# A change to a kernel

A Trainium2 kernel in Tile. Each change is traced through the code before it is run; then its result is given, and at the end why.

## The inputs

From the reference program:

~~~python
D_MODEL = 2048
BATCH = 1
SEQ = 256
DEPTH = 1
N_META = 16
POOL_WIDTH = D_MODEL // 2
POOL_WINDOWS = (2, 4, 8, 16)
N_POOL_GROUPS = len(POOL_WINDOWS)
POOL_GROUP_DIM = POOL_WIDTH // N_POOL_GROUPS
CONV_WIDTH = D_MODEL // 2
CONV_KERNEL = 31
D_FF = 4 * D_MODEL
IN_COLS = POOL_WIDTH + 2 * CONV_WIDTH + 2 * D_MODEL
RMS_EPS = 1e-6
LN_EPS = 1e-5
kernel_name = "hybrid_pool_conformer_gated_block"
_drawn_inputs = setup_inputs
def setup_inputs(seed: int = 0) -> dict:
    key = jax.random.key(seed)
    ks = jax.random.split(key, 24)
    f32 = jnp.float32
    n = lambda k, shape, s: jax.random.normal(k, shape, f32) * s
    gain = lambda k, shape: 1.0 + 0.05 * jax.random.normal(k, shape, f32)
    return {
        "x": jax.random.normal(ks[0], (BATCH, SEQ, D_MODEL), f32),
        "meta": n(ks[1], (N_META, D_MODEL), 1.0),
        "g_pre_mix": gain(ks[2], (DEPTH, D_MODEL)),
        "w_in": n(ks[3], (DEPTH, D_MODEL, IN_COLS), D_MODEL ** -0.5),
        "w_pool_grp": n(ks[4], (DEPTH, N_POOL_GROUPS, POOL_GROUP_DIM, POOL_GROUP_DIM), POOL_GROUP_DIM ** -0.5),
        "pool_scale": gain(ks[5], (DEPTH, POOL_WIDTH)),
        "w_pool_out": n(ks[6], (DEPTH, POOL_WIDTH, D_MODEL), POOL_WIDTH ** -0.5),
        "w_dw": n(ks[7], (DEPTH, CONV_KERNEL, CONV_WIDTH), CONV_KERNEL ** -0.5),
        "b_dw": n(ks[8], (DEPTH, CONV_WIDTH), 0.02),
        "conv_ln_g": gain(ks[9], (DEPTH, CONV_WIDTH)),
        "conv_ln_b": n(ks[10], (DEPTH, CONV_WIDTH), 0.02),
        "w_conv_out": n(ks[11], (DEPTH, CONV_WIDTH, D_MODEL), CONV_WIDTH ** -0.5),
        "w_o": n(ks[12], (DEPTH, D_MODEL, D_MODEL), D_MODEL ** -0.5),
        "g_post_mix": gain(ks[13], (DEPTH, D_MODEL)),
        "g_pre_mlp": gain(ks[14], (DEPTH, D_MODEL)),
        "w_up": n(ks[15], (DEPTH, D_MODEL, D_FF), D_MODEL ** -0.5),
        "w_down": n(ks[16], (DEPTH, D_FF, D_MODEL), D_FF ** -0.5),
        "g_post_mlp": gain(ks[17], (DEPTH, D_MODEL)),
    }
def setup_inputs(seed=0):
    import zlib
    import numpy as np
    out = dict(_drawn_inputs(seed))
    spreads = {}
    factors = {'b_dw': 3.682, 'conv_ln_b': 6.905}
    for name, (base, spread) in spreads.items():
        noise = np.random.default_rng([zlib.crc32(name.encode()), seed]).standard_normal(out[name].shape)
        drawn = base * np.exp(spread * noise) if base else spread * noise
        out[name] = __import__('jax').numpy.asarray(drawn.astype(out[name].dtype))
    for name, factor in factors.items():
        out[name] = (out[name] * factor).astype(out[name].dtype)
    return out
~~~

## The kernel

This version passes the check below. Parts that the changes do not touch are left out, as marked.

~~~python
from contextlib import ExitStack
import concourse.bass as bass
import concourse.tile as tile
from concourse import mybir
from concourse.masks import make_identity
from concourse._compat import with_exitstack
F32 = mybir.dt.float32
F32R = mybir.dt.float32r
AF = mybir.ActivationFunctionType
ALU = mybir.AluOpType
PSUM = bass.MemoryType.PSUM
P = 128
CK = 4
CW = 512
RMS_EPS = 1e-6
LN_EPS = 1e-5
class Plan:
# ... lines 18 to 23 left out
    def add(self, engine, cost, f, reads=(), writes=(), late=0.0):
        i = len(self.work)
        before = set()
        for b in reads:
            if b in self.writer:
                before.add(self.writer[b])
        for b in writes:
            before.update(self.readers.get(b, ()))
            if b in self.writer:
                before.add(self.writer[b])
        for b in reads:
            self.readers.setdefault(b, []).append(i)
        for b in writes:
            self.writer[b] = i
            self.readers[b] = []
        before.discard(i)
        self.work.append((engine, cost, f, sorted(before), late))
    def order(self):
        n = len(self.work)
        after = [[] for _ in range(n)]
        for i, (_, _, _, before, _) in enumerate(self.work):
# ... lines 45 to 47 left out
        for i, (engine, cost, _, _, _) in enumerate(self.work):
# ... lines 49 to 51 left out
        for i in reversed(range(n)):
            _, cost, _, _, late = self.work[i]
# ... lines 54 to 62 left out
        for _ in range(n):
# ... lines 64 to 72 left out
            e, cost, _, _, late = self.work[best]
# ... lines 74 to 80 left out
        return sorted(range(n), key=lambda i: (start[i], i))
    def emit(self):
        for i in self.order():
            self.work[i][2]()
@with_exitstack
def hybrid_block(ctx: ExitStack, tc: tile.TileContext, ins: dict, out: bass.AP):
# ... lines 87 to 89 left out
    T, D = x.shape
    M = meta.shape[0]
    L = M + T
    NT = T // P
    KD = D // P
    w_in = ins["w_in"][0]
    w_grp = ins["w_pool_grp"][0]
    NG, GD, _ = w_grp.shape
    w_pool_out = ins["w_pool_out"][0]
    w_conv_out = ins["w_conv_out"][0]
    w_o = ins["w_o"][0]
# ... lines 101 to 103 left out
    TAPS, CC = w_dw.shape
# ... lines 105 to 110 left out
    const = ctx.enter_context(tc.tile_pool(name="const", bufs=1))
    big = ctx.enter_context(tc.tile_pool(name="big", bufs=1))
    raws = ctx.enter_context(tc.tile_pool(name="raws", bufs=3))
    parts = ctx.enter_context(tc.tile_pool(name="parts", bufs=1))
    tmp = ctx.enter_context(tc.tile_pool(name="tmp", bufs=2))
    psA = ctx.enter_context(tc.tile_pool(name="psA", bufs=6, space=PSUM))
    psB = ctx.enter_context(tc.tile_pool(name="psB", bufs=2, space=PSUM))
    def f32(ap):
        return ap.bitcast(F32)
    def acc_tile(name):
        return psA.tile([P, CW], F32, tag="acc", name=name)
    def misc_tile(name):
        return psB.tile([P, CW], F32, tag="misc", name=name)
    ctx.enter_context(tc.manual_schedule())
    pending = []
    late = []
# ... lines 127 to 129 left out
    def flush(n=0):
        while len(late) > n:
            late.pop(0)()
    def drain(us=None):
        credit["us"] += us or 0.0
        while pending and (us is None or credit["us"] >= pending[0][0]):
            cost, f = pending[0]
            if f is late and late:
                if us is not None:
                    break
                flush()
            pending.pop(0)
# ... lines 142 to 148 left out
    def columns(w, k0, nk, c0, shape=(CK, CW)):
        ck, cw = shape
        return [(w[(k0 + kc) * P:(k0 + kc + ck) * P, c0:c0 + cw]
                 .rearrange("(k p) c -> p k c", p=P), shape) for kc in range(0, nk, ck)]
    NB = D // CW
    G0 = PW + 2 * CC
    HALF = (2 * CK, CW // 2)
    HALF_CW = CW // 2
    stream = []
    for h in range(CC // HALF_CW):
        for c0 in (PW, PW + CC):
            stream += columns(w_in, 0, KD, c0 + h * HALF_CW, HALF)
    for h in range(PW // HALF_CW):
        stream += columns(w_in, 0, KD, h * HALF_CW, HALF)
    standing_chunks = set()
    for n in range(2 * D // CW):
        stream += columns(w_in, 0, KD, G0 + n * CW)
    stream.append((w_grp.rearrange("g (k p) c -> p (g k) c", p=P), (NG * GD // P, GD)))
# ... lines 167 to 175 stand in the diff
    stream += columns(w_up, 0, KD, 0)
# ... lines 177 to 195 stand in the diff
        n = at["n"]
# ... lines 197 to 208 stand in the diff
        for n_, queue in first if n < FIRST else ((rows, nc.sync),):
            sl = slice(i, i + n_)
            queue.dma_start(raw[:, sl, :], src[:, sl, :])
            i += n_
        def high(sl):
            nc.scalar.copy(hi[:, sl, :], raw[:, sl, :])
        def low(sl):
            nc.vector.tensor_sub(lo[:, sl, :], raw[:, sl, :], f32(hi[:, sl, :]))
        def piece(i):
            def f():
                sl = slice(i * k, (i + 1) * k)
# ... lines 220 to 229 stand in the diff
    def fetch(ahead=2):
        for c in range(ahead + 1):
            if c == len(opened) and at["n"] < len(stream):
                open_chunk()
            if c < len(opened):
                split_pieces(c)
        flush()
        return opened.pop(0)[:2]
    ident = const.tile([P, P], F32, name="ident")
    make_identity(nc, ident)
    ones = const.tile([P, P], F32, name="ones")
    nc.gpsimd.memset(ones, 1.0)
    warm = const.tile([P, 1], F32, name="warm")
    def warm_up(func):
        nc.scalar.activation(warm, ones[:, 0:1], func)
    const.tile([P, 3 * LINE], F32, name="shift")
    x_in = big.tile([P, NT, D], F32, tag="k8", bufs=2, name="x_in")
    m_in = big.tile([M, D], F32, tag="a", name="m_in")
    xv = x.rearrange("(t p) d -> p t d", p=P)
    XB = D // CW
    cols, n_cols = {}, 0
    for name in ("g_pre_mix", "pool_scale", "b_dw", "conv_ln_g", "conv_ln_b", "g_pre_mlp"):
        cols[name] = n_cols
        n_cols += ins[name].shape[1] // P
    vecs = const.tile([P, n_cols], F32, name="vecs")
    def load_rows(queue, *names):
        rows = tmp.tile([48, P], F32, tag="g", name=f"rows_{names[0]}")
# ... lines 257 to 283 left out
    ssq = const.tile([P, NT + 1, XB], F32, name="ssq")
# ... lines 285 to 288 left out
        for _ in range(n):
# ... lines 290 to 292 left out
    def meta_tokens():
        pt = acc_tile("xm")[:, :KD * M].rearrange("p (k m) -> p k m", k=KD)
# ... lines 295 to 304 left out
    def x_tile(k):
        pt = acc_tile(f"xt_{k}")[:, :T]
# ... lines 307 to 313 left out
    def sq_tile(b, t):
        sl = slice(b * CW, (b + 1) * CW)
        junk = tmp.tile([P, CW], F32, tag="junk", bufs=1, name=f"sqx_{b}_{t}")
        src, n = (x_in[:, t, sl], P) if t < NT else (m_in[:, sl], M)
# ... lines 318 to 328 left out
        nc.vector.reduce_sum(tot, ssq, axis=mybir.AxisListType.X)
# ... lines 330 to 343 left out
        for t, lo_, n in [(NT, 0, M)] + [(t, M + t * P, P) for t in range(NT)]:
# ... lines 345 to 352 left out
    def mm2_high(acc, hi, act, k, cs, start, ts=slice(0, T), stop=False):
        off = act.shape[3] - T
        nc.tensor.matmul(acc.rearrange("p (a t) -> p a t", a=2)[:, :, ts], hi[:, k[0], cs],
                         act[:, k[1], :, off + ts.start:off + ts.stop], start=start, stop=stop,
                         skip_group_check=True)
    def mm2_low(acc, lo, act, k, cs, stop=False):
# ... lines 359 to 362 left out
        mm2_high(acc, hi, act, k, cs, first, stop=last)
        mm2_low(acc, lo, act, k, cs, stop=last)
    def acc_tiles(name, n=CW // P):
        return [acc_tile(f"acc_{name}_{j}") for j in range(n)]
    def project(act, nk, evac, name, mm=mm2, width=CW, shape=HALF, fill=0.0):
        ck, cw = shape
        accs = [acc[:, :width] for acc in acc_tiles(name, cw // P)]
        for kc in range(nk // ck):
# ... lines 371 to 386 left out
    def split(dst, k, src):
        def f():
            nc.scalar.copy(dst[:, k, 0, :], src)
            nc.vector.tensor_sub(dst[:, k, 1, :], src, f32(dst[:, k, 0, :]))
        late.append(f)
# ... lines 392 to 399 left out
            def f():
                c = conv["c"][:, q, :]
                nc.vector.scalar_tensor_tensor(c, conv["a"][:, q, i:i + T], taps[:, q, i:i + 1],
                                               c, op0=ALU.mult, op1=ALU.add)
# ... lines 404 to 410 left out
        def f(j, acc):
            q = j0 + j
            g = tmp.tile([P, L], F32, tag="g", name=f"g_{q}")
            nc.vector.tensor_mul(g, acc[:, :L], rb)
            def gated():
                nc.scalar.activation(g, g, AF.Sigmoid)
                nc.vector.tensor_mul(conv["a"][:, q, PAD:], gv.pop(0), g)
                pending.extend(conv_tile(q))
            late.append(gated)
# ... lines 420 to 428 left out
    accs = [acc[:, :L] for acc in acc_tiles("v0", HALF_CW // P)]
# ... lines 430 to 439 left out
        for j, acc in enumerate(accs):
# ... lines 441 to 448 left out
        for j, acc in enumerate(accs):
            evac_v(j, acc)
    def tap_columns():
        rows_to_columns(*other_rows)
        pt = misc_tile("taps_t")
# ... lines 454 to 465 left out
    items = [square_item(s_) for s_ in squares]
# ... lines 467 to 472 left out
    z = big.tile([P, KP, L], F32, tag="s1", name="z")
    GK = GD // P
    def evac_z(j0):
        def f(j, acc):
            nc.vector.tensor_mul(z[:, j0 + j, :], acc[:, :L], rb)
# ... lines 478 to 484 left out
    def pool_items(g):
        w = 1 << g
        src = level(g - 1)[:, GK:, :] if g else z
        dst = level(g)
        lo_ = 2 * w - 1
        q0 = g * GK
        box = {}
        def add(q):
            def f():
                nc.vector.tensor_add(dst[:, q:q + GK, lo_:], src[:, q:q + GK, lo_:],
                                     src[:, q:q + GK, lo_ - w:L - w])
            return f
        def diff():
            box["dm"] = dm = tmp.tile([P, GK, T], F32, tag="junk", bufs=1, name=f"dm_{g}")
# ... lines 499 to 502 left out
        def low():
            nc.vector.tensor_sub(d[:, q0:q0 + GK, 1, :], box["dm"], f32(d[:, q0:q0 + GK, 0, :]))
# ... lines 505 to 524 left out
    QW = 4
# ... lines 526 to 528 left out
        def f():
            c = conv["c"][:, q:q + QW, :]
            nc.vector.tensor_sub(c, c, wide(ln["mean"]))
            late.append(lambda: nc.scalar.activation(ln["sq"][:, q:q + QW, :], c, AF.Square))
        return f
    def ln_root():
# ... lines 535 to 541 left out
        late.append(root)
# ... lines 543 to 547 left out
    pending += [(0.2, ln_root), FETCH, (1.8, ln_newton)]
    def block_t(acc, hi, lo, act, kc, nk, t, ks=range(CK)):
        ts_ = slice(t * P, (t + 1) * P)
        for k in ks:
            kk = kc * CK + k
            for n, (a_, w_) in enumerate(((0, hi), (0, lo), (1, hi))):
                nc.tensor.matmul(acc, act(kk)[:, a_, ts_], w_[:, k, :],
                                 start=kk == 0 and n == 0, stop=kk == nk - 1 and n == 2)
    after = []
    def project_t(act, nk, evac, name, fill=0.0):
        accs = acc_tiles(name, NT)
        for kc in range(nk // CK):
            hi, lo = fetch()
            for t, acc in enumerate(accs):
                block_t(acc, hi, lo, act, kc, nk, t)
                if kc == nk // CK - 1:
                    evac(t, acc)
                if fill:
# ... lines 566 to 581 stand in the diff
    def u_of(k):
        return u[:, k, :, M:]
    def evac_gate(b, n):
        def f(t, acc):
            late.append(lambda: nc.scalar.activation(sg[b][:, t, block(n)], acc, AF.Sigmoid,
                                                     scale=sc["r"][:, t:t + 1]))
        return f
    for b in range(2):
        sg[b] = big.tile([P, NT, D], F32, tag=f"s{b}", name=f"sg{b}")
        for n in range(NB):
            project_t(u_of, KD, evac_gate(b, n), f"gate{b}{n}", fill=2.5)
    y = big.tile([P, KP, 2, T], F32R, tag="k8", bufs=2, name="y")
    hi, lo = fetch()
    for g in range(NG):
        for j in range(GK):
            q = g * GK + j
            acc = (acc_tile if q < KP - 2 else misc_tile)(f"acc_grp_{q}")[:, :T]
            for k in range(GK):
                mm3(acc, hi, lo, d, (g * GK + k, g * GK + k), slice(j * P, (j + 1) * P),
                    k == 0, k == GK - 1)
            nc.scalar.activation(y[:, q, 0, :], acc, AF.Copy, scale=col("pool_scale", q))
            nc.vector.scalar_tensor_tensor(y[:, q, 1, :], acc, col("pool_scale", q),
                                           f32(y[:, q, 0, :]), op0=ALU.mult, op1=ALU.subtract)
    drain(2.0)
    def ln_out():
        ln["out"] = big.tile([P, KC, 2, T], F32R, tag="k8", bufs=2, name="s_act")
    def ln_items(q0):
        c = conv["c"][:, q0:q0 + QW, :]
        sig = ln["sq"][:, q0:q0 + QW, :]
        def normed():
            nc.vector.tensor_mul(c, c, wide(ln["r"]))
            def affine():
                for q in range(q0, q0 + QW):
                    g_b = dict(scale=col("conv_ln_g", q), bias=col("conv_ln_b", q))
# ... lines 616 to 618 left out
            late.append(affine)
        def swish():
            nc.vector.tensor_mul(c, c, sig)
            late.append(lambda: nc.scalar.copy(ln["out"][:, q0:q0 + QW, 0, :], c))
        def low():
            nc.vector.tensor_sub(ln["out"][:, q0:q0 + QW, 1, :], c,
                                 f32(ln["out"][:, q0:q0 + QW, 0, :]))
        return [(1.1, f) for f in (normed, swish, low)]
    def ln_act():
        a_, b_ = ln_items(0), ln_items(QW)
        pending[0:0] = [a_[0], b_[0], FETCH, a_[1], b_[1], FETCH, a_[2], b_[2]]
    pending += [(0, ln_out), (0, ln_act)]
    def evac_pool(n):
        def f(t, acc):
            nc.vector.tensor_mul(sg[0][:, t, block(n)], acc, sg[0][:, t, block(n)])
        return f
    def y_of(k):
        return y[:, k, :, :]
    for n in range(NB):
        project_t(y_of, KP, evac_pool(n), f"po{n}", fill=2.4)
    drain()
# ... lines 640 to 675 stand in the diff
            self.v, self.q, self.r = (const.tile([P, NT, 1], F32, name=f"{n}_{name}")
                                      for n in "vqr")
        def start(self, t):
            nc.vector.reduce_sum(self.v[:, t], self.ssq[:, t, :NB - 1], axis=mybir.AxisListType.X)
            nc.vector.tensor_scalar(self.v[:, t], self.v[:, t], 1.0 / D, RMS_EPS,
                                    op0=ALU.mult, op1=ALU.add)
        def steps(self, t, last=None):
            v, q, r = self.v[:, t], self.q[:, t], self.r[:, t]
            def root():
                nc.vector.scalar_tensor_tensor(v, self.ssq[:, t, NB - 1:] if last is None else last,
                                               1.0 / D, v, op0=ALU.mult, op1=ALU.add)
                nc.scalar.activation(q, v, AF.Sqrt)
            def newton1():
                nc.vector.reciprocal(r, q)
                nc.vector.scalar_tensor_tensor(q, r, v, r, op0=ALU.mult, op1=ALU.mult)
            def newton2():
                nc.vector.tensor_scalar(q, q, -0.5, 1.5, op0=ALU.mult, op1=ALU.add)
                nc.vector.tensor_mul(r, r, q)
            return root, newton1, newton2
        def finish(self, t):
            for f in self.steps(t):
                f()
    norm1 = Norm("mix")
    norm3 = Norm("mlp")
    def square_of(src, norm, t, n, scale=1.0):
# ... lines 701 to 722 stand in the diff
        for i in range(nk):
            for t in range(n):
                nc.tensor.transpose(pt[:, i, t * P:(t + 1) * P],
                                    h1[:, t0 + t, (k0 + i) * P:(k0 + i + 1) * P], ident)
        sl = slice(t0 * P, (t0 + n) * P)
        def high():
            for i in range(nk):
                nc.scalar.activation(u2[:, k0 + i, 0, sl], pt[:, i, :], AF.Copy,
                                     scale=col("g_pre_mlp", k0 + i))
        def low(i):
            nc.vector.scalar_tensor_tensor(
                u2[:, k0 + i, 1, sl], pt[:, i, :], col("g_pre_mlp", k0 + i),
# ... lines 735 to 748 stand in the diff
    norm1.finish(0)
    for n in range(2):
        residual(0, n)
    last_block(0)
    def both(parts):
        high, low = parts
# ... lines 755 to 764 stand in the diff
    chain[0]()
    high()
    residual(0, 2)
    for i, f in enumerate(chain[1:]):
        f()
        low(i)
    for i in range(len(chain) - 1, CK):
# ... lines 772 to 779 stand in the diff
                kk = kc * CK + k
                mm2_high(acc, ups[kc][0], u2, (k, kk), slice(j * P, (j + 1) * P),
                         t == 0 and kk == 0, slice(t * P, (t + 1) * P))
    def up_low(kc):
        for k in range(CK):
            for j, acc in enumerate(accs):
                mm2_low(acc, ups[kc][1], u2, (k, kc * CK + k), slice(j * P, (j + 1) * P))
    up_high(0, 0)
    both(u2_tiles(0, 1, 2 * CK, CK))
    up_high(1, 0)
    parts_ = u2_tiles(1, 1, 0, CK)
    residual(1, 1)
    both(parts_)
    up_high(2, 0)
    both(u2_tiles(1, 1, CK, CK))
    residual(1, 2)
# ... lines 796 to 802 stand in the diff
    up_high(1, 1)
    up_low(1)
    open_chunk()
    split_pieces(0)
    for k0 in (3 * CK, 3 * CK + 2):
        high, low = u2_tiles(0, NT, k0, 2)
        high()
        low(0)
        low(1)
    up_high(2, 1)
    up_low(2)
    hi, lo = fetch()
    flush()
    A1, A2, S3, S1 = range(4)
    S2, S4 = 2, 3
    KH = PF // (2 * P)
    forms = []
    for b in range(2):
        room = big.tile([P, b * LINE + KD * T], F32R, tag=f"s{b}", name=f"forms_{b}")
        forms.append(room[:, b * LINE:].rearrange("p (f k a t) -> p f k a t", f=4, k=KH, a=2))
    F_raw = big.tile([P, 2 * NT * D // 2], F32, tag="k8", bufs=2, name="F_raw")
    F = F_raw[:, :NT * D // 2].rearrange("p (t n c) -> p t n c", t=NT, n=2)
    Q = F_raw[:, NT * D // 2:].rearrange("p (f k t) -> p f k t", f=4, k=KH)
    S3Q, S1Q, S4Q, SQ = range(4)
    S2Q = S3Q
    room_of = {}
    for b, tag in enumerate("ac"):
        room_of[b] = big.tile([P, CK * CW], F32, tag=tag, name=f"raw_{tag}")
    for b in range(3):
        room_of[2 + b] = raws.tile([P, CK * CW], F32, tag="raw", name=f"raw_m{b}")
# ... lines 833 to 838 left out
    plan = Plan()
    FIRST_PIECE = "U1a0 U1a1 U1b0 R U1b1 P1 X1 X3"
    PIECE = "U1a0 U1a1 P1 X1 U1b0 U1b1 X3"
    NEXT = "U0a0+ P5 X2 P6 X4 P7 U0a1+ P3 U0b0+ P2 U0b1+ P4"
    LAST_PIECE = "U1a0 U1a1 Y1 U1b0 U1b1 X1 Y3 Y2 Y4 X2 X3 X4"
    steps = []
    for i in range(NP):
        text = (FIRST_PIECE + " " + NEXT if i == 0 else
                PIECE + " " + NEXT if i < NP - 1 else LAST_PIECE)
        steps += [(s[:-1], i + 1) if s[-1] == "+" else (s, i) for s in text.split()]
    products = [s for s in steps if s[0] != "R"]
# ... lines 850 to 856 left out
    def source(what, i):
        if what[0] == "U":
            h, pr, c = int(what[1]), "ab".index(what[2]), int(what[3])
            return columns(w_up, c * HALF[0], HALF[0], i * PF + h * CW + pr * HALF_CW, HALF)[0]
        h, n = AT[what]
        return columns(w_down, (i * 2 + h) * KH, KH, n * CW)[0]
    def raw_of(s, i):
        return (RAW_OF.get(s, s), i)
    uses = []
    for m_, (s, i) in enumerate(products):
        if m_ >= len(opened):
            if s in SUM_FOR:
                uses.append((m_, "sum", [(r, i) for r in SUM_FOR[s]]))
            uses.append((m_, "split", [raw_of(s, i)]))
    last_use = {}
    to_load = []
    for n, (_, _, raws_) in enumerate(uses):
        for r in raws_:
            if r not in last_use:
                to_load.append(r)
            last_use[r] = n
    free_rooms = list(room_of)
    room_at = {}
    def load(r):
        src, (rows, width) = source(*r)
        room = room_at[r] = free_rooms.pop(0)
        plan.add("SP", 3.2, lambda: nc.sync.dma_start(
            room_of[room].rearrange("p (k c) -> p k c", k=rows), src),
            writes=(f"raw{room}",), late=2.0)
    def loads():
# ... lines 887 to 894 stand in the diff
            done = len(last_use_order) - len(uses)
            _, what, raws_ = uses.pop(0)
            rooms = [room_at[r] for r in raws_]
            names = [f"raw{r}" for r in rooms]
            if what == "sum":
                a_, b_ = (room_of[r][:, :CK * CW] for r in rooms)
                plan.add("DVE", 2.29, lambda: nc.vector.tensor_add(a_, a_, b_),
                         reads=names, writes=names[:1])
            else:
# ... lines 904 to 918 stand in the diff
                plan.add("DVE", 2.29, low, reads=names + [f"hi{q}"], writes=(f"lo{q}",))
            for r in raws_:
                if last_use[r] == done:
                    free_rooms.append(room_at[r])
            loads()
    last_use_order = list(uses)
    ssq2 = const.tile([P, NT, NB], F32, name="ssq2")
    r2 = const.tile([P, NT], F32, name="r2")
    box2 = {}
    def square_h1(t, n):
        return lambda: square_of(h1[:, t, block(n)], ssq2, t, n)
    def mean2():
        box2["v"] = v = tmp.tile([P, NT], F32, tag="tot", name="tot2")
        nc.vector.reduce_sum(v, ssq2, axis=mybir.AxisListType.X)
        nc.vector.tensor_scalar(v, v, 1.0 / D, RMS_EPS, op0=ALU.mult, op1=ALU.add)
    def root2():
        box2["q"] = tmp.tile([P, NT], F32, tag="rs", bufs=1, name="rs_q_2")
        nc.scalar.activation(box2["q"], box2["v"], AF.Sqrt)
    def diag2():
        rsqrt(r2, box2["q"], box2["v"])
        box2["diag"] = []
        for t in range(NT):
            dg = tmp.tile([P, P], F32, tag="g", name=f"diag2_{t}")
            nc.vector.tensor_scalar_mul(dg, ident, r2[:, t:t + 1])
            box2["diag"].append(dg)
    def rows2():
        for t in range(NT):
            nc.tensor.matmul(banks["b"][:, t * P:(t + 1) * P], ones, box2["diag"][t],
                             start=True, stop=True)
    def up_pair(h, pr, i, accs, acc_names, s_name, s_tile):
        box = {}
        def half(j):
            def f():
                box[j] = tmp.tile([P, T], F32, tag="v", bufs=5, name=f"half_{h}{pr}{j}_{i}")
                nc.scalar.copy(box[j], accs[j][:, :T])
            return f
        def total(j):
            def f():
                if j == 0:
                    box["s"] = s_tile().rearrange("p (j t) -> p j t", j=2)
                nc.vector.tensor_add(box["s"][:, j, :], box[j], accs[j][:, T:])
# ... lines 960 to 963 left out
        rest = (h, pr, i, s_name, box)
# ... lines 965 to 969 left out
    def relu_squared(h, pr, i, s_name, box):
        ks = slice(2 * pr, 2 * pr + 2)
# ... lines 972 to 979 left out
        def a_(f):
# ... lines 981 to 983 left out
        A = f"A{h}{pr}"
        plan.add("ACT", 0.75, square, reads=(s_name,), writes=(s_name,))
        if i < NP - 1 and h == 0:
            plan.add("ACT", 0.42, lambda: nc.scalar.copy(q_(S1Q), a_(A2)),
                     reads=(s_name,), writes=(f"q1{pr}",))
            plan.add("DVE", 0.42, lambda: nc.vector.tensor_sub(q_(S3Q), a_(A1), a_(A2)),
                     reads=(s_name,), writes=(f"q3{pr}",))
        elif i < NP - 1:
            plan.add("DVE", 0.42, lambda: nc.vector.tensor_sub(q_(S1Q), q_(S1Q), a_(A2)),
                     reads=(s_name, f"q1{pr}"), writes=(f"q1{pr}",))
            plan.add("DVE", 0.42, lambda: nc.vector.scalar_tensor_tensor(
                q_(S2Q), q_(S3Q), -1.0, a_(A2), op0=ALU.mult, op1=ALU.subtract),
                reads=(s_name, f"q3{pr}"), writes=(f"q3{pr}",))
            plan.add("DVE", 0.42, lambda: nc.vector.tensor_add(q_(S4Q), a_(A1), q_(S2Q)),
                     reads=(s_name, f"q3{pr}"), writes=(f"q4{pr}",))
        def dst(part):
            return G[:, A1:A2 + 1, ks, part, :]
        def src():
            return box["s"].rearrange("p j (f t) -> p f j t", f=2)
        plan.add("ACT", 0.68, lambda: nc.scalar.copy(dst(0), src()), reads=(s_name,), writes=(A,))
        plan.add("DVE", 0.70, lambda: nc.vector.tensor_sub(dst(1), src(), f32(dst(0))),
                 reads=(s_name, A), writes=(A + "l",))
# ... lines 1006 to 1013 left out
    def split_form(b, f, name, q, q_name):
        G = forms[b]
        src = [f"{q_name}{pr}" for pr in range(2)]
        plan.add("ACT", 0.68, lambda: nc.scalar.copy(G[:, f, :, 0, :], Q[:, q]),
                 reads=src, writes=(name,))
        plan.add("DVE", 0.70, lambda: nc.vector.tensor_sub(
            G[:, f, :, 1, :], Q[:, q], f32(G[:, f, :, 0, :])),
            reads=src + [name], writes=(name + "l",))
# ... lines 1022 to 1033 left out
    def down(acc, box, h, f, start, stop, cs=slice(0, CW)):
# ... lines 1035 to 1041 left out
    BANK = {"P1": "a", "P6": "a", "P7": "a", "P4": "a", "P5": "b", "P3": "b", "P2": "b"}
    OPENS = ("P1", "P5", "P2")
    GIVES = {"P1": (0, 0, 1, True), "P2": (0, 0, 1, False), "P3": (0, 1, 1, False),
# ... lines 1045 to 1047 left out
        t, n, sign, first_ = GIVES[s]
        bank, dst, name = banks[BANK[s]], F[:, t, n, :], f"F{2 * t + n}"
        def f():
            if i == 0 and first_:
                nc.vector.tensor_scalar_mul(dst, bank, float(sign))
            else:
                (nc.vector.tensor_add if sign > 0 else nc.vector.tensor_sub)(dst, dst, bank)
# ... lines 1055 to 1059 left out
        h, pr, c = int(s[1]), "ab".index(s[2]), int(s[3])
        pair = [banks["u0"], banks["u1"]]
        for j in range(2):
            def f(j=j):
                for k in range(HALF[0]):
                    kk = c * HALF[0] + k
                    mm2(pair[j], split_at[m_]["hi"], split_at[m_]["lo"], u2, (k, kk),
                        slice(j * P, (j + 1) * P), kk == 0, kk == KD - 1)
# ... lines 1068 to 1088 left out
            plan.add("DVE", 0.69, lambda t=t, name=name: nc.vector.tensor_add(
                F[:, t, n, :], F[:, t, n, :], banks[name]), reads=(name, blk), writes=(blk,))
# ... lines 1091 to 1096 left out
        def f():
            for k in range(CK):
                kk = 3 * CK + k
                cs = slice(j * P, (j + 1) * P)
                if kk < KD - 1:
                    mm2(accs[j], hi, lo, u2, (k, kk), cs, False, False)
                else:
                    mm2_low(accs[j], lo, u2, (k, kk), cs)
                    mm2_high(accs[j], hi, u2, (k, kk), cs, False, stop=True)
# ... lines 1106 to 1117 left out
    for pr in range(2):
        up_done(0, pr, 0, accs[2 * pr:2 * pr + 2], [f"x{pr}{j}" for j in range(2)])
    m_ = 0
# ... lines 1121 to 1124 left out
            plan.add("DVE", 0.4, lambda: nc.vector.tensor_copy(rb[:, :T], banks["b"][:, :T]),
                     reads=("b",), writes=("rb",))
# ... lines 1127 to 1143 left out
        half_, room = c0 // (D // 2), (F, Fx)
# ... lines 1145 to 1147 left out
        src, name = tokens_of(t, n)
# ... lines 1149 to 1151 left out
        src, name = tokens_of(t, n)
        plan.add("DVE", 0.69, lambda: nc.vector.tensor_mul(
            dst_of(t, n * CW, (n + 1) * CW), src, g_mlp[:, block(n)]),
            reads=(name, f"raw{room_g}"), writes=(f"out{t}{n}", name if n < 2 else f"raw{room_f}"))
# ... lines 1156 to 1164 left out
    plan.add("DVE", 0.69, lambda: nc.vector.tensor_copy(Fx[:, 1, 1, :], banks["x11"]),
             reads=("x11",), writes=("rest", f"raw{room_f}"))
# ... lines 1167 to 1169 left out
            def f(dst=dst, c0=c0, c1=c1, queue=(nc.sync, nc.scalar)[n % 2]):
                nc.vector.scalar_tensor_tensor(dst, dst, norm3.r[:, t], h1[:, t, c0:c1],
                                               op0=ALU.mult, op1=ALU.add)
                queue.dma_start(ov[:, t, c0:c1], dst)
# ... lines 1174 to 1200 left out
            nc.vector.tensor_add(s_, Fx[:, 1, 1, cs], banks["ab"[e]][:, cs])
            junk = tmp.tile([P, CW], F32, tag="junk", bufs=1, name=f"sq_last_{e}")
# ... lines 1203 to 1235 left out
~~~

## The check

Each version is built for the chip and then run in the instruction-level simulator with its race detector on. The run must end, and the outputs must be finite and agree with the reference within bounds. A version can fail by a data race, a semaphore race, a deadlock, NaN or inf, wrong values, a read of memory that it has not written, or a refusal by the build. The simulator fills memory that was never written with NaN and refuses most reads of bytes that still belong to an earlier tile. Tile gives a tile its slot at its first write; tiles of one tag take their slots in the order in which the code first writes them, while other ready work may be reordered; a deadlock over slots is found when the kernel is built.

## Change 1, to the kernel above

~~~diff
--- before.py
+++ after.py
@@ -167,9 +167,8 @@
     for w, nk in ((w_pool_out, KP), (w_conv_out, KC)):
         for n in range(NB):
             stream += columns(w, 0, nk, n * CW)
-    for n in range(NB):
-        stream += columns(w_o, 0, KD, n * CW)
-    spare = {len(stream) + 1: "s0", len(stream) + 2: "s1"}
+    stream += columns(w_o, 0, 2 * CK, 0)[::-1]
+    UP0 = len(stream)
     PF = 2 * CW
     NP = FF // PF
     standing_chunks.update(range(len(stream), len(stream) + NB + 2))
@@ -177,19 +176,18 @@
     stream += columns(w_up, 0, KD, CW, HALF)
     FIRST = KD // HALF[0]
     opened = []
-    at = {"n": 0}
+    at = {"n": 0, "parts": 0}
     LINE = 16
-    PLACES = {n: (2, 1) for n in standing_chunks}
     KEYS = [f"{tag}{b}" for tag in ("lo", "hi") for b in range(3)]
     ready = {}
     def part_room(key, name):
         return parts.tile([P, CK * CW + 3 * LINE], F32R, tag=key, name=name)
     for key in KEYS:
         ready[key] = part_room(key, f"{key[:2]}_{key[2]}")
-    def part_tile(tag, n):
+    def part_tile(tag, n, standing=False):
         key = f"{tag}{n % 3}"
         room = ready.pop(key) if key in ready else part_room(key, f"{tag}_{n}")
-        place = PLACES.get(n, (1, 1))[("hi", "lo").index(tag)]
+        place = 2 if standing and tag == "hi" else 1
         shift = (place - 1 - 3 * KEYS.index(key)) % 4 * LINE
         return room[:, shift:shift + CK * CW]
     def open_chunk(first=((2, nc.sync),) * 4):
@@ -197,12 +195,9 @@
         at["n"] += 1
         src, (rows, width) = stream[n]
         raw = raws.tile([P, CK * CW], F32, tag="raw", name=f"raw_{n}")
-        if n in spare:
-            both = big.tile([P, 2, CK * CW], F32R, tag=spare[n], name=f"parts_{n}")
-            hi, lo = both[:, 0, :], both[:, 1, :]
-        else:
-            hi, lo = part_tile("hi", n), part_tile("lo", n)
-        raw, hi, lo = (t.rearrange("p (k c) -> p k c", k=rows) for t in (raw, hi, lo))
+        hi, lo = (part_tile(tag, at["parts"], n in standing_chunks) for tag in ("hi", "lo"))
+        at["parts"] += 1
+        flat, (raw, hi, lo) = raw, (t.rearrange("p (k c) -> p k c", k=rows) for t in (raw, hi, lo))
         pieces = rows if n < FIRST + 1 else 1
         k = rows // pieces
         i = 0
@@ -220,10 +215,7 @@
                 high(sl)
                 low(sl)
             return f
-        todo = [piece(i) for i in range(pieces)]
-        if n in spare:
-            todo = [lambda: high(slice(0, rows)), lambda: low(slice(0, rows))]
-        opened.append((hi, lo, todo))
+        opened.append((hi, lo, [piece(i) for i in range(pieces)], flat))
     def split_pieces(c):
         while opened[c][2]:
             opened[c][2].pop(0)()
@@ -566,16 +558,6 @@
                     drain(fill / NT)
             while after:
                 after.pop(0)()
-    def project_t_but_two(act, nk, accs):
-        n = nk // CK
-        for kc in range(n - 2):
-            hi, lo = fetch()
-            for t, acc in enumerate(accs):
-                block_t(acc, hi, lo, act, kc, nk, t)
-        return [fetch(1), fetch(0)]
-    def project_t_two(act, nk, accs, two, t):
-        for i, (hi, lo) in enumerate(two):
-            block_t(accs[t], hi, lo, act, nk // CK - 2 + i, nk, t)
     sg = [None, None]
     def block(n):
         return slice(n * CW, (n + 1) * CW)
@@ -640,36 +622,48 @@
     warm_up(AF.Sqrt)
     m = big.tile([P, LINE + KD * 2 * T], F32R, tag="um", name="m")[:, LINE:].rearrange(
         "p (k a t) -> p k a t", k=KD, a=2)
-    def to_features(n, t, mt):
-        def f():
-            pt = misc_tile(f"mt_{n}_{t}").rearrange("p (k c) -> p k c", k=CK)
+    def feature_steps(n, t, mt):
+        box = {}
+        def turn():
+            box["pt"] = pt = misc_tile(f"mt_{n}_{t}").rearrange("p (k c) -> p k c", k=CK)
             for i in range(CK):
                 nc.tensor.transpose(pt[:, i, :], mt[:, i * P:(i + 1) * P], ident)
-            dst = m[:, n * CK:(n + 1) * CK, :, t * P:(t + 1) * P]
-            nc.scalar.copy(dst[:, :, 0, :], pt)
-            nc.vector.tensor_sub(dst[:, :, 1, :], pt, f32(dst[:, :, 0, :]))
-        return f
+        dst = m[:, n * CK:(n + 1) * CK, :, t * P:(t + 1) * P]
+        def high():
+            nc.scalar.copy(dst[:, :, 0, :], box["pt"])
+        def low():
+            nc.vector.tensor_sub(dst[:, :, 1, :], box["pt"], f32(dst[:, :, 0, :]))
+            if n < 2:
+                nc.scalar.copy(A[:, t, n], box["pt"])
+        return turn, high, low
+    def mt_of(n, t):
+        return mts[:, (n * NT + t) % (CC // CW * 2), :]
     def evac_conv(n):
         def f(t, acc):
-            mt = mts[:, (n * NT + t) % (CC // CW * 2), :]
+            mt = mt_of(n, t)
             nc.vector.tensor_mul(mt, acc, sg[1][:, t, block(n)])
             nc.vector.tensor_add(mt, mt, sg[0][:, t, block(n)])
-            blocks.append(to_features(n, t, mt))
+            blocks.extend(feature_steps(n, t, mt))
         return f
     def s_act_of(k):
         return ln["out"][:, k, :, :]
+    A = big.tile([P, NT, 2, CK, P], F32, tag="a", name="A")
+    def sums_of_m():
+        a11, a12, a21, a22 = (A[:, t, h] for t in range(2) for h in range(2))
+        nc.vector.tensor_sub(a11, a11, a21)
+        nc.vector.tensor_sub(a21, a21, a22)
+        nc.vector.scalar_tensor_tensor(a22, a11, -1.0, a22, op0=ALU.mult, op1=ALU.subtract)
+        nc.vector.tensor_add(a12, a12, a22)
     mts = big.tile([P, CC // CW * 2, CW], F32, tag="c", name="mts")
     blocks = []
     for n in range(NB):
-        after += blocks
+        after += blocks + [sums_of_m] * (n == 2)
         blocks.clear()
         project_t(s_act_of, KC, evac_conv(n), f"co{n}")
-    after += blocks
     h1 = big.tile([P, NT, D], F32, tag="k8", bufs=2, name="h1")
     nc.gpsimd.dma_start(h1, xv)
-    g_mix = big.tile([P, D], F32, tag="a", name="g_mix")
-    nc.gpsimd.dma_start(g_mix, ins["g_post_mix"].broadcast_to([P, D]))
     og = big.tile([P, NT, D], F32, tag="k8", bufs=2, name="og")
+    later = {}
     class Norm:
         def __init__(self, name):
             self.ssq = const.tile([P, NT, NB], F32, name=f"ssq_{name}")
@@ -701,22 +695,250 @@
         junk = tmp.tile([P, CW], F32, tag="junk", bufs=1, name=f"sq_{norm}_{n}_{t}")
         nc.scalar.activation(junk, src, AF.Square, scale=scale, accum_out=norm[:, t, n:n + 1])
     def last_factor(dst, acc, n):
-        nc.vector.tensor_mul(dst, acc, g_mix[:, block(n)])
-    def evac_o(n):
-        def f(t, acc):
-            square_of(acc, norm1.ssq, t, n)
-            last_factor(og[:, t, block(n)], acc, n)
-            if n == NB - 2:
-                norm1.start(t)
-        return f
+        nc.vector.tensor_mul(dst, acc, later["g_mix"][:, block(n)])
     def residual(t, n):
         nc.vector.scalar_tensor_tensor(
             h1[:, t, block(n)], og[:, t, block(n)], norm1.r[:, t], h1[:, t, block(n)],
             op0=ALU.mult, op1=ALU.add)
     def m_of(k):
         return m[:, k, :, :]
-    for n in range(NB - 1):
-        project_t(m_of, KD, evac_o(n), f"o{n}")
+    plan = Plan()
+    HALVES = ("hi", "lo")
+    SA1, SA2, SA3, SA4 = ((1, 0), (1, 1), (0, 0), (0, 1))
+    B_OF = {"P1": (0, 0), "P2": (1, 0), "P3": (1, 1), "P5": (0, 0), "P6": (0, 0), "P4": (0, 0),
+            "P7": (1, 1)}
+    A_OF = {"P1": (0, 0), "P2": (0, 1), "P4": (1, 1)}
+    FORM_OF = {"P3": SA4, "P5": SA1, "P6": SA2, "P7": SA3}
+    INTO = {"P1": "a", "P2": "c00", "P3": "c01", "P5": "b", "P6": "a", "P4": "c10", "P7": "a"}
+    GIVES_O = {"P1": [(0, 0, 1)], "P6": [(0, 1, -1)], "P7": [(1, 0, 1), (1, 1, -1)],
+               "P5": [(0, 1, 1), (1, 1, 1)]}
+    PAIRS = ("P2 P1 X02 P3 P5 X12 P6 P4 X03 P7 X13", "P2 P1 P3 X02 P5 P6 P4 X03 P7 X12 X13")
+    WAITS = {(0, "P1", 0): "X02", (0, "P5", 0): "X12", (0, "P5", 1): "X12", (0, "P7", 1): "X13",
+             (1, "P1", 0): "X02"}
+    flush()
+    assert at["n"] == UP0 and len(opened) == 2
+    room_of = {b: opened[b][3] for b in range(2)}
+    room_of[2] = raws.tile([P, CK * CW], F32, tag="raw", name="raw_o2")
+    wide_room = big.tile([P, 2, CK * CW], F32, tag="s1", name="raw_o")
+    for b in range(2):
+        room_of[3 + b] = wide_room[:, b, :]
+    Sf = big.tile([P, NT, 2, CK, 2, P], F32R, tag="s0", name="forms_o")
+    free_rooms = [2, 3, 4]
+    room_at = {("B", 0, 1, 0): 0, ("B", 0, 0, 0): 1}
+    steps = [(pr, s) for pr, text in enumerate(PAIRS) for s in text.split()]
+    def raw_key(pr, s):
+        if s[0] == "P":
+            return ("B", pr) + B_OF[s]
+        return ("X", pr, int(s[2]), int(s[1]))
+    def source_o(key):
+        _, pr, kb, n = key
+        return columns(w_o, kb * CK, CK, (2 * pr + n) * CW)[0][0]
+    def room_view(room):
+        return room_of[room][:, :CK * CW].rearrange("p (k c) -> p k c", k=CK)
+    last_use, wanted = {}, []
+    for i, (pr, s) in enumerate(steps):
+        key = raw_key(pr, s)
+        last_use[key] = i
+        if s == "P4":
+            last_use[("B", pr, 1, 0)] = i
+        if key not in wanted and key not in room_at:
+            wanted.append(key)
+    wanted += [("U", n) for n in range(3)]
+    def loads_o():
+        while wanted and free_rooms:
+            key = wanted[0]
+            if key[0] == "U":
+                free_rooms.sort()
+                if free_rooms[0] > 2:
+                    return
+                src, (rows, _) = stream[UP0 + key[1]]
+            else:
+                src, rows = source_o(key), CK
+            wanted.pop(0)
+            room = room_at[key] = free_rooms.pop(0)
+            plan.add("SP", 3.2, lambda room=room, src=src, rows=rows: nc.sync.dma_start(
+                room_of[room][:, :CK * CW].rearrange("p (k c) -> p k c", k=rows), src),
+                writes=(f"raw{room}",), late=2.0)
+    def add_second(room, pr, kb):
+        src = source_o(("B", pr, kb, 1))
+        plan.add("POOL", 1.0, lambda: nc.gpsimd.dma_start(room_view(room), src, accum_op=ALU.add),
+                 reads=(f"raw{room}",), writes=(f"raw{room}",), late=9.0)
+    banks_o = {}
+    boxes = {}
+    first_p = at["parts"] - 2
+    for i in range(2):
+        boxes[i] = dict(zip(HALVES, opened[i][:2]))
+    opened.clear()
+    def split_room(i, room, rows=CK, up=False):
+        box, n, q = boxes.setdefault(i, {}), first_p + i, (first_p + i) % 3
+        raw = room_of[room][:, :CK * CW]
+        def high():
+            box["flat"] = part_tile("hi", n, up)
+            nc.scalar.copy(box["flat"], raw)
+            box["hi"] = box["flat"].rearrange("p (k c) -> p k c", k=rows)
+        def low():
+            lo = part_tile("lo", n, up)
+            nc.vector.tensor_sub(lo, raw, f32(box["flat"]))
+            box["lo"] = lo.rearrange("p (k c) -> p k c", k=rows)
+        plan.add("ACT", 1.91, high, reads=(f"raw{room}",), writes=(f"hi{q}",))
+        plan.add("DVE", 2.29, low, reads=(f"raw{room}", f"hi{q}"), writes=(f"lo{q}",))
+    def add_rooms(to, room):
+        a_, b_ = room_of[to][:, :CK * CW], room_of[room][:, :CK * CW]
+        plan.add("DVE", 2.29, lambda: nc.vector.tensor_add(a_, a_, b_),
+                 reads=(f"raw{to}", f"raw{room}"), writes=(f"raw{to}",))
+    def weights_o(i):
+        pr, s = steps[i]
+        key = raw_key(pr, s)
+        room = room_at[key]
+        if s == "P6":
+            other = room_at[("B", pr, 1, 1)]
+            add_rooms(room, other)
+            add_second(other, pr, 0)
+        if s == "P4":
+            add_rooms(room, room_at[("B", pr, 1, 0)])
+        if i >= 2:
+            split_room(i, room)
+        if s == "P1":
+            add_second(room, pr, 0)
+        for k_, last in last_use.items():
+            if last == i:
+                free_rooms.append(room_at[k_])
+        loads_o()
+    def forms_o(f):
+        dst, src, name = Sf[:, f[0], f[1]], A[:, f[0], f[1]], f"S{f[0]}{f[1]}"
+        plan.add("ACT", 0.68, lambda: nc.scalar.copy(dst[:, :, 0, :], src), reads=("A",),
+                 writes=(name,))
+        plan.add("DVE", 0.70, lambda: nc.vector.tensor_sub(dst[:, :, 1, :], src,
+                                                           f32(dst[:, :, 0, :])),
+                 reads=("A", name), writes=(name,))
+    def multiply(acc, box, form, start, stop, ks=range(CK)):
+        for k in ks:
+            for n, (a_, w_) in enumerate(((0, "hi"), (0, "lo"), (1, "hi"))):
+                nc.tensor.matmul(acc, form(k, a_), box[w_][:, k, :],
+                                 start=start and k == 0 and n == 0, stop=stop and k == CK - 1 and n == 2, skip_group_check=True)
+    def m_block(t, kb):
+        return lambda k, a_: m[:, kb * CK + k, a_, t * P:(t + 1) * P]
+    begun = set()
+    def product_o(i):
+        pr, s = steps[i]
+        q = (first_p + i) % 3
+        parts_ = [f"hi{q}", f"lo{q}"]
+        if s[0] == "X":
+            n, kb = int(s[1]), int(s[2])
+            for t in range(NT):
+                if t and pr and n:
+                    continue
+                bank = f"c{t}{n}"
+                start = (pr, bank) not in begun
+                begun.add((pr, bank))
+                plan.add("PE", 2.72, lambda t=t, start=start, bank=bank: multiply(
+                    banks_o[bank], boxes[i], m_block(t, kb), start, kb == 3),
+                    reads=parts_ + [f"m{kb}{t}"], writes=(f"{bank}",))
+            return
+        bank = INTO[s]
+        start = s in ("P1", "P5") or bank[0] == "c" and (pr, bank) not in begun
+        if bank[0] == "c":
+            begun.add((pr, bank))
+        if s in A_OF:
+            form, names = m_block(*A_OF[s]), []
+        else:
+            f = FORM_OF[s]
+            form, names = (lambda k, a_: Sf[:, f[0], f[1], k, a_, :]), [f"S{f[0]}{f[1]}"]
+        plan.add("PE", 2.72, lambda: multiply(banks_o[bank], boxes[i], form, start, True),
+                 reads=parts_ + names, writes=(bank,))
+        if s in GIVES_O:
+            give_o(pr, s, bank)
+    waiting = {}
+    def give_o(pr, s, bank):
+        j = "ab".index(bank)
+        st = og[:, j, block(NB - 1)]
+        plan.add("ACT", 0.62, lambda: nc.scalar.copy(st, banks_o[bank]), reads=(bank,),
+                 writes=(f"st{j}",))
+        for e, (t, n, sign) in enumerate(GIVES_O[s]):
+            if (pr, s, e) in WAITS:
+                waiting.setdefault((pr, WAITS[pr, s, e]), []).append((t, n, sign, j, st))
+            else:
+                add_o(pr, t, n, sign, j, st)
+    def add_o(pr, t, n, sign, j, st):
+        name = f"c{t}{n}"
+        new = (pr, name) not in begun
+        begun.add((pr, name))
+        def f():
+            dst = banks_o[name]
+            if new:
+                nc.vector.tensor_scalar_mul(dst, st, float(sign))
+            else:
+                (nc.vector.tensor_add if sign > 0 else nc.vector.tensor_sub)(dst, dst, st)
+        plan.add("DVE", 0.69, f, reads=(f"st{j}",), writes=(name,))
+    def new_banks(pr, order):
+        for name in order:
+            def f(name=name):
+                banks_o[name] = acc_tile(f"o{pr}_{name}")
+            plan.add("PE", 0.0, f, writes=(name,))
+    def m_last(t):
+        f_pe, f_hi, f_lo = feature_steps(NB - 1, t, mt_of(NB - 1, t))
+        plan.add("PE", 0.45, f_pe, writes=(f"mt{t}",))
+        plan.add("ACT", 0.62, f_hi, reads=(f"mt{t}",), writes=(f"m3{t}",))
+        plan.add("DVE", 0.69, f_lo, reads=(f"mt{t}", f"m3{t}"), writes=(f"m3{t}",))
+    def load_g_mix():
+        later["g_mix"] = g = big.tile([P, D], F32, tag="a", name="g_mix")
+        nc.gpsimd.dma_start(g, ins["g_post_mix"].broadcast_to([P, D]))
+    def evac_o(n, t, bank):
+        plan.add("ACT", 0.92, lambda: square_of(banks_o[bank], norm1.ssq, t, n), reads=(bank,),
+                 writes=("junk", f"ssq{t}"))
+        plan.add("DVE", 0.69, lambda: last_factor(og[:, t, block(n)], banks_o[bank], n),
+                 reads=(bank, "g_mix"), writes=(f"og{t}{n}",))
+    new_banks(0, ("c00", "c10", "c01", "c11", "a", "b"))
+    loads_o()
+    for f in (SA4, SA1, SA2, SA3):
+        forms_o(f)
+    plan.add("POOL", 1.0, load_g_mix, writes=("A", "g_mix"), late=3.0)
+    for i in range(2):
+        weights_o(i)
+    for i, (pr, s) in enumerate(steps):
+        for w in range(max(i, 2), min(i + 3, len(steps))):
+            if w not in boxes:
+                weights_o(w)
+        if (pr, s) == (1, "P2"):
+            new_banks(1, ("c00", "c10", "c01", "c11"))
+        product_o(i)
+        for rest in waiting.pop((pr, s), ()):
+            add_o(pr, *rest)
+        if i < NT:
+            m_last(i)
+        if pr == 0 and s == "X13":
+            for n in range(2):
+                for t in range(NT):
+                    evac_o(n, t, f"c{t}{n}")
+        if pr == 1 and s == "P7":
+            for t in range(NT):
+                evac_o(2, t, f"c{t}0")
+                plan.add("DVE", 0.4, lambda t=t: norm1.start(t), reads=(f"ssq{t}",),
+                         writes=(f"v{t}",))
+    split_room(len(steps), room_at["U", 0], CK, True)
+    at["parts"] = first_p + len(steps) + 1
+    at["n"] += 3
+    early = {}
+    def split_early(n, tag, gone):
+        raw = room_of[room_at["U", n]][:, :CK * CW]
+        def high():
+            early[n] = both = big.tile([P, 2, CK * CW], F32R, tag=tag, name=f"parts_up{n}")
+            nc.scalar.copy(both[:, 0, :], raw)
+        def low():
+            nc.vector.tensor_sub(early[n][:, 1, :], raw, f32(early[n][:, 0, :]))
+        name = f"raw{room_at['U', n]}"
+        plan.add("ACT", 1.91, high, reads=(name,), writes=[f"early{n}"] + gone)
+        if n == 2:
+            return low
+        plan.add("DVE", 2.29, low, reads=(name, f"early{n}"), writes=(f"early{n}",))
+    split_early(1, "s0", [f"S{t}{h}" for t in range(2) for h in range(2)])
+    late_low = split_early(2, "s1", ["raw3", "raw4"])
+    plan.emit()
+    last_o = [banks_o["c01"], banks_o["c11"]]
+    two = [boxes[len(steps) - 2], boxes[len(steps) - 1]]
+    ups = [(boxes[len(steps)]["hi"], boxes[len(steps)]["lo"])]
+    ups += [tuple(early[n][:, e, :].rearrange("p (k c) -> p k c", k=CK) for e in range(2))
+            for n in (1, 2)]
     u2 = m
     def u2_tiles(t0, n, k0, nk):
         pt = misc_tile(f"ht_{t0}_{k0}").rearrange("p (k c) -> p k c", k=nk)
@@ -735,14 +957,6 @@
                 f32(u2[:, k0 + i, 0, sl]), op0=ALU.mult, op1=ALU.subtract)
         return high, low
     assert NT == 2 and NB == 4 and CK == 4
-    last_o = acc_tiles("o_last", NT)
-    two = project_t_but_two(m_of, KD, last_o)
-    while len(opened) < 3:
-        open_chunk()
-    split_pieces(1)
-    split_pieces(0)
-    opened[2][2].pop(0)()
-    project_t_two(m_of, KD, last_o, two, 0)
     def last_block(t):
         last_factor(og[:, t, block(NB - 1)], last_o[t], NB - 1)
     square_of(last_o[0], norm1.ssq, 0, NB - 1)
@@ -755,10 +969,10 @@
         high()
         for i in range(CK):
             low(i)
-    block_t(last_o[1], *two[0], m_of, NB - 2, KD, 1)
-    block_t(last_o[1], *two[1], m_of, NB - 1, KD, 1, (0, 1))
+    multiply(last_o[1], two[0], m_block(1, 2), False, False)
+    multiply(last_o[1], two[1], m_block(1, 3), False, False, (0, 1))
     both(u2_tiles(0, 1, 0, CK))
-    block_t(last_o[1], *two[1], m_of, NB - 1, KD, 1, (2, 3))
+    multiply(last_o[1], two[1], m_block(1, 3), False, True, (2, 3))
     square_of(last_o[1], norm1.ssq, 1, NB - 1)
     high, low = u2_tiles(0, 1, CK, CK)
     chain = norm1.steps(1)
@@ -772,8 +986,6 @@
         low(i)
     residual(1, 0)
     accs = acc_tiles("up00")
-    ups = list(opened)
-    opened.clear()
     def up_high(kc, t):
         for k in range(CK):
             for j, acc in enumerate(accs):
@@ -796,7 +1008,7 @@
     last_block(1)
     residual(1, 3)
     residual(0, 3)
-    ups[2][2].pop(0)()
+    late_low()
     up_high(0, 1)
     up_low(0)
     both(u2_tiles(1, 1, 2 * CK, CK))
@@ -887,8 +1099,8 @@
         while to_load and free_rooms:
             load(to_load.pop(0))
     split_at = {}
-    first_n = at["n"] - len(opened)
-    for m_, (hi_, lo_, _) in enumerate(opened):
+    first_n = at["parts"] - len(opened)
+    for m_, (hi_, lo_, _, _) in enumerate(opened):
         split_at[m_] = {"hi": hi_, "lo": lo_}
     def weights(m_):
         while uses and uses[0][0] <= m_:
@@ -904,15 +1116,14 @@
                 box = split_at[m_] = {}
                 raw = room_of[rooms[0]][:, :CK * CW]
                 n, q = first_n + m_, (first_n + m_) % 3
-                if products[m_][0][0] == "U":
-                    PLACES[n] = (2, 1)
-                rows, width = HALF if products[m_][0][0] == "U" else (CK, CW)
+                up = products[m_][0][0] == "U"
+                rows = HALF[0] if up else CK
                 def high():
-                    box["flat"] = part_tile("hi", n)
+                    box["flat"] = part_tile("hi", n, up)
                     nc.scalar.copy(box["flat"], raw)
                     box["hi"] = box["flat"].rearrange("p (k c) -> p k c", k=rows)
                 def low():
-                    lo = part_tile("lo", n)
+                    lo = part_tile("lo", n, up)
                     nc.vector.tensor_sub(lo, raw, f32(box["flat"]))
                     box["lo"] = lo.rearrange("p (k c) -> p k c", k=rows)
                 plan.add("ACT", 1.91, high, reads=names, writes=(f"hi{q}",))
~~~

### Trace

1. The hunks, in order.
 - Stream: w_o shrinks to two reversed chunks, `spare` goes, and `UP0` marks w_up.
 - `part_tile` rotates by `at["parts"]`. `opened` gains the flat raw tile.
 - `project_t_but_two` and `project_t_two` go.
 - `to_features` becomes three steps. `A` (tag "a") and `sums_of_m` are new. g_mix moves into a plan.
 - The o-projection becomes a Strassen-Winograd plan: `Sf` on s0, `wide_room` on s1, six psA banks, accumulating DMAs on gpsimd, staging in `og`.
 - w_up chunks 0 to 2 go through `split_room` and `split_early`. The tail uses `multiply`, `late_low` and the new `ups`.
 - `first_n` uses `at["parts"]`.

2. Does `assert at["n"] == UP0 and len(opened) == 2` hold? With X chunks before w_o, the last conv `fetch()` has X-1, X and X+1 open, all split, and pops one. Two remain and `at["n"]` is X+2 = `UP0`. The reversal puts kb=1 first, matching `("B",0,1,0): 0` and steps[0] = P2 (`B_OF` (1,0)). P1 gets kb=0.

3. Algebra. `sums_of_m` leaves A00 = a11-a21, A10 = a21-a22, A11 = W = a21-a11-a22, A01 = a12+W. B rooms: P5 uses B00+B01; P6 adds B11; P4 adds B10; P7 uses B11+B01.
 - C00 = P1+P2.
 - C01 = P3+P5-(P1+P6): B00 gives (a21-a22)-a11-W = 0, B01 gives (a21-a22)-W = a11, B11 gives a12.
 - C10 = P4+(P1+P6+P7): B00 gives a21, B01 and B11 give 0, B10 gives a22.
 - C11 = P5-(P1+P6+P7): B00 gives 0, B01 gives a21, B11 gives a22, B10 gives 0. That is a21·B01 + a22·B11, as wanted.
 
 `GIVES_O` has exactly these signs.

4. Is `A` complete before the sums? At n=1 `after` holds the n=0 steps, at n=2 the n=1 steps and then `sums_of_m`. The FIFO pop runs all four `nc.scalar.copy(A[:, t, n], box["pt"])` first. Blocks of n=3 run in `m_last`; `mt_of(3,t)` is slot 2+t, just written by `evac_conv(3)`. X03 and X13 read `m3{t}`, so they follow.

5. Raw rooms by hand. Start: X02→2, B11→3, X12→4. Step 2 frees 2 (X03), step 5 frees 4 (X13), step 7 frees 0 and 1 (B10', B00'), step 8 gives B11'→2, step 9 X02'→3, step 10 X03'→4. Step 14 gives X12'→3; step 17 frees 0 and 1: X13'→0, U0→1. Step 18 frees 4, and `if free_rooms[0] > 2: return` refuses it. Step 19 gives U1→2; step 21 gives U2→0. Every key is loaded before its weights are prepared, and no U sits in `wide_room`, so `early[2]` on s1 reads nothing from the slot it replaces.

6. Accumulating DMA. Room 1 is split before `add_second(room, pr, 0)` adds B01. P6 adds B11 into it and only then adds B01 to the other room. The accesses carry `raw{room}` as read and write, and the framework places completion waits on true tile overlaps. The Trainium skill's DMA page allows accumulation only on the GpSimd path and warns that nothing holds the destination between read and write; each such DMA is alone on its room. Both sides are fp32.

7. Part rooms. Step w uses slot (first_p+w)%3, and weights go at most two ahead of the product, so the slot's last reader is product w-3. After the plan, X12' (20), X13' (21) and U0 (22) hold three distinct slots. `at["parts"]` becomes first_p+23, whose slot is X12's; that room is reopened after the tail products. The next two take X13's and U0's, after `up_low(0)`.

8. Slots by tag. `A` is 2·2·4·128·4 = 8192 bytes, equal to g_mix. Load of g_mix writes name "A", behind the form reads. `Sf` is 16384 bytes, as are sg, `wide_room` and `early`. sg's last read is `evac_conv(3)`. `early[1]` writes all S names, so it follows their products. Who holds tag "a" during the conv projection stands partly in left-out lines; nothing printed reads an old tenant after `drain()`.

9. og staging: `st` is og[:, j, block(3)]. Evacuations write blocks 0 to 2; block 3 is rewritten by `last_block` after `plan.emit()`. Copies and adds share `st{j}`, so P6 cannot overwrite P1's copy before its delayed add.

10. PSUM, pair 0. c00 starts at P2, c10 at X02, c01 at P3, c11 at X12; P5's adds wait for X12. Later matmuls carry no start and meet set bits, so they add to what VectorE wrote. `a` starts at P1 and goes through P6 and P7, each copy out ordered by the bank name. P7's subtraction for c11 comes after X13, before evacuation.

11. PSUM, pair 1, is stranger. c11 gets `tensor_scalar_mul(dst, st, ...)` at P5 and then P7's subtraction; `if t and pr and n: continue` skips its matmuls. The tail calls `multiply(last_o[1], two[0], m_block(1, 2), False, False)`. No start ever occurs in this tile. Are stale bits a fault? The Trainium skill's PSUM page says VectorE writes leave the bits alone, and a flagless matmul adds where the bit is set but overwrites where clear; its general advice is a zero seed. psA has six slots, and `a` and `b` stay live, so the new c tiles take slots of pair 0's c tiles. Each of those had a [128,512] matmul with start and flagless ones after, so every bit of the bank is set in all four quadrants. The non-zero seed is added to. The value is right, and `skip_group_check=True` is on the call.

12. Can new c banks deadlock? `new_banks(1)` writes each name after the evacuations that read it, so one old slot is released for every new first write. For `up00`, a, b, c00 and c10 are free: four tiles, four slots, while last_o keeps two.

13. Operand legality. VectorE adds take one PSUM input plus SBUF `st`. F32R operands `Sf`, `m`, parts and `early` are written by scalar copies or vector subtracts. Stationary is [128,128], moving [128,512], one bank. gpsimd touches SBUF only.

14. Rebinding and closures. `room_of`, `plan`, `steps` and `last_use` are reassigned later, but all plan closures have run by then; `late_low` holds `raw` as a local. `late_low()` comes before `up_low(2)` and before the `open_chunk()` that reuses raw slots. `at["n"] += 3` makes that call open w_up chunk 3. `ssq` n=0..2 precede `norm1.start(t)`; n=3 enters through `steps`. `Plan.order` for the engine name "POOL" lies in left-out lines.

15. Weighing. No printed line yields a fault. The riskiest new access is the flagless tail accumulation onto the VectorE-seeded c11; it is closed by `start = (pr, bank) not in begun` in pair 0, whose full-width matmuls leave the bits of every reused bank set. What remains is the unseen tenant of tag "a" and the unseen plan lines. The forecast is that the version passes.

Verdict before the run: it passes the check (chance of passing: 77 in 100).

### Result

The version passed the check.

## Why change 1 passed

A near version read memory that it had not written, or went out of bounds:

~~~text
RuntimeError: Attempt to read data for psum tensor o1_c00_4023 (id: 103) accessed memory that's potentially conflicting with
  - o0_c00_3720 (line 121, id: 95)
~~~

From that version to this one:

~~~diff
--- before.py
+++ after.py
@@ -900,5 +900,5 @@
             if w not in boxes:
                 weights_o(w)
-        if (pr, s) == (1, "P1"):
+        if (pr, s) == (1, "P2"):
             new_banks(1, ("c00", "c10", "c01", "c11"))
         product_o(i)
~~~

Pair 1 could break most easily where the old banks are exchanged for new ones. Its text starts "P2 P1 P3 X02", and `INTO` sends P2 to c00. `begun` is updated as the plan is written, so P2 takes `start` true, and X02's matmul on c00 later takes `start` false and accumulates.

That is sound only if both closures find the same tile in `banks_o["c00"]`. The line `if (pr, s) == (1, "P2"):` puts `new_banks` ahead of that product, so P2 writes all 512 columns of `o1_c00` before anything reads it.

The near version tests `(1, "P1")`. P2's closure then still finds pair 0's c00. Only afterwards does `banks_o` change, and `begun` already marks c00 as started. `o1_c00` gets no starting write, and its first access accumulates over bytes that belong to `o0_c00`, the two tensors in the message. The reader is likely X02's first matmul, because P1's add waits for X02; the message names no instruction.

The deciding rule is the check's stated refusal of bytes owned by an earlier tile. The new tile lies on a full bank that P2 had just filled, and PE matmuls complete in program order, so the chip would probably still form the right sum. Not run.

The trace in hindsight. The forecast was right. Steps 3, 5, 9 and 10 recount correctly, and step 11 correctly closes the VectorE-seeded c11 through the bits left by pair 0. The gap is in step 12: it tests `new_banks(1)` for slot deadlock only and never asks whether the rebinding precedes P2, the first pair 1 product into c00. Step 15 names c11 as the riskiest access, while the near run shows how c00 breaks. Step 8 left the earlier tenant of tag "a" open and step 14 left `Plan.order` open; the pass settles both for the simulator only.

To carry over. When closures look up a tile by name at emit time while a start flag is fixed at plan time, check that the rebinding of the name stands before the first product that takes the start.
